# A change to a kernel

A Trainium2 kernel in raw Bass. Each change is traced through the code before it is run; then its result is given, and at the end why.

## The inputs

From the reference program:

~~~python
D_MODEL = 1024
BATCH = 1
SEQ = 1024
DEPTH = 1
CHUNK = 64
Q_BLOCK = 128
SB_HEAD_DIM = 64
SB_WIDTH = D_MODEL // 2
SB_HEADS = SB_WIDTH // SB_HEAD_DIM
GLA_HEADS = 4
GLA_K_WIDTH = D_MODEL // 4
GLA_V_WIDTH = D_MODEL // 2
GLA_KEY_DIM = GLA_K_WIDTH // GLA_HEADS
GLA_VAL_DIM = GLA_V_WIDTH // GLA_HEADS
GLA_RANK = 16
GLA_GATE_TEMP = 16.0
N_BRANCH = 2
EPS = 1e-6
IN_SPLITS = (SB_WIDTH, SB_WIDTH, SB_WIDTH, SB_WIDTH,
             GLA_K_WIDTH, GLA_K_WIDTH, GLA_V_WIDTH, GLA_V_WIDTH,
             GLA_RANK,
             D_MODEL, D_MODEL)
N_IN = 4 * SB_WIDTH + 2 * GLA_K_WIDTH + 2 * GLA_V_WIDTH + GLA_RANK + N_BRANCH * D_MODEL
kernel_name = "stickbreak_gla_gated_hybrid"
_drawn_inputs = setup_inputs
def setup_inputs(seed: int = 0) -> dict:
    key = jax.random.key(seed)
    ks = jax.random.split(key, 12)
    f32 = jnp.float32
    x = jax.random.normal(ks[0], (BATCH, SEQ, D_MODEL), f32)
    g_pre = 1.0 + 0.02 * jax.random.normal(ks[1], (DEPTH, D_MODEL), f32)
    w_in = jax.random.normal(ks[2], (DEPTH, D_MODEL, N_IN), f32) * D_MODEL ** -0.5
    b_gate = 0.01 * jax.random.normal(ks[3], (DEPTH, N_BRANCH * D_MODEL), f32)
    w_alpha_up = jax.random.normal(ks[4], (DEPTH, GLA_RANK, GLA_K_WIDTH), f32) * GLA_RANK ** -0.5
    b_alpha_up = 0.01 * jax.random.normal(ks[5], (DEPTH, GLA_K_WIDTH), f32)
    g_gla_norm = 1.0 + 0.02 * jax.random.normal(ks[6], (DEPTH, GLA_VAL_DIM), f32)
    w_o_sb = jax.random.normal(ks[7], (DEPTH, SB_WIDTH, D_MODEL), f32) * SB_WIDTH ** -0.5
    w_o_gla = jax.random.normal(ks[8], (DEPTH, GLA_V_WIDTH, D_MODEL), f32) * GLA_V_WIDTH ** -0.5
    w_out = jax.random.normal(ks[9], (DEPTH, D_MODEL, D_MODEL), f32) * D_MODEL ** -0.5
    g_final = 1.0 + 0.02 * jax.random.normal(ks[10], (D_MODEL,), f32)
    return {"x": x, "g_pre": g_pre, "w_in": w_in, "b_gate": b_gate,
            "w_alpha_up": w_alpha_up, "b_alpha_up": b_alpha_up, "g_gla_norm": g_gla_norm,
            "w_o_sb": w_o_sb, "w_o_gla": w_o_gla, "w_out": w_out, "g_final": g_final}
def setup_inputs(seed=0):
    import zlib
    import numpy as np
    out = dict(_drawn_inputs(seed))
    spreads = {}
    factors = {'g_pre': 3.721,
     'b_gate': 28.864,
     'b_alpha_up': 24.25,
     'g_gla_norm': 23.582,
     'g_final': 8.487}
    for name, (base, spread) in spreads.items():
        noise = np.random.default_rng([zlib.crc32(name.encode()), seed]).standard_normal(out[name].shape)
        drawn = base * np.exp(spread * noise) if base else spread * noise
        out[name] = __import__('jax').numpy.asarray(drawn.astype(out[name].dtype))
    for name, factor in factors.items():
        out[name] = (out[name] * factor).astype(out[name].dtype)
    return out
~~~

## The kernel

This version passes the check below. Parts that the changes do not touch are left out, as marked.

~~~python
from contextlib import ExitStack
import concourse.bass as bass
from concourse import mybir
ALU = mybir.AluOpType
ACT = mybir.ActivationFunctionType
F32 = mybir.dt.float32
F32R = mybir.dt.float32r
BF16 = mybir.dt.bfloat16
I32 = mybir.dt.int32
P = 128
HALF = 512
NEG = -1.0e30
EPS = 1e-6
D = 1024
SEQ = 1024
SBW = D // 2
HD = 64
GKW = D // 4
GVW = D // 2
DV = 128
CH = 64
RANK = 16
KT = D // P
ST = SEQ // P
PAIRS = SBW // P
NCH = SEQ // CH
COL_Q, COL_K, COL_V, COL_Z = 0, SBW, 2 * SBW, 3 * SBW
COL_GQ = 4 * SBW
COL_GK = COL_GQ + GKW
COL_GV = COL_GK + GKW
COL_GZ = COL_GV + GVW
COL_LR = COL_GZ + GVW
COL_GA = COL_LR + RANK
COL_GB = COL_GA + D
MM_HALF = KT * 3
STEPS = 18
SHARE = [12, 11, 10, 10, 10, 11, 12, 12] + [8, 9, 10, 11, 11, 12, 12, 12] + [7, 12]
assert sum(SHARE) == 8 * MM_HALF
STACK_STEPS = (9, 14, 17)
SECOND_STEPS = (1, 3, 4)
def plan_projection():
    work = [(j, h, k, p) for j in range(4) for h in range(2) for k in range(KT) for p in range(3)]
    steps, at = [], 0
    for share in SHARE:
        steps.append(work[at:at + share])
        at += share
    return steps
def plan_rounds():
    rounds = []
    for step in range(STEPS):
        if step in (1, 2):
            rounds.append(("v", step, step - 1))
        if 1 <= step <= 16:
            unit = step - 1
            blocks = unit % 8 + 1
            for b in range(0, blocks, 4):
                rounds.append(("w", step, unit, b, min(4, blocks - b)))
    return rounds
def mix(tile, items):
    total = 2 * MM_HALF
    place = [it[1] if isinstance(it, tuple) else (n + 1) * total // (len(items) + 1)
             for n, it in enumerate(items)]
    names = [it[0] if isinstance(it, tuple) else it for it in items]
    cuts = sorted(set(place + [0, MM_HALF, total]))
    events = []
    for a, b in zip(cuts, cuts[1:]):
        events += [name for name, at in zip(names, place) if at == a]
        events.append(("mm", tile, a, b))
        if b % MM_HALF == 0:
            events.append(("ev", tile, b // MM_HALF - 1))
    return events
def gla_events(hp):
    start = mix(0, [("alpha", 4), ("log1", 6), ("log2", MM_HALF)]) + ["decay", "end"]
    if hp == 0:
        return (["v0"] + start + mix(1, [("v1", 18), ("k0", 30), ("k1", 38)])
                + mix(2, [(f"kv{c}", 2 + 3 * c) for c in range(NCH - 1)])
                + mix(3, [(f"sc{r}", 2 + 3 * r) for r in range(4)] + [(f"o{r}", 18 + 8 * r) for r in range(4)])
                + ["norm"] + mix(4, [(f"out{r}", 26 + 5 * r) for r in range(4)]))
    return (start + mix(1, [("v0", 18), ("k0", 30), ("k1", 38)])
            + mix(2, [("v1", 5)] + [(f"kv{c}", 12 + 3 * c) for c in range(NCH - 4)])
            + mix(3, [(f"kv{NCH - 4 + c}", 3 * c) for c in range(3)] + [(f"sc{r}", 9 + 3 * r) for r in range(4)]
                  + [(f"o{r}", 24 + 6 * r) for r in range(4)])
            + ["norm", "gate", ("gm", 0, 24), ("gs", 0), ("gev", 0), ("gs", 1), ("gm", 24, 34), "out0", ("gs", 2),
               ("gm", 34, 38), "out1", ("gs", 3), ("gm", 38, 42), "out2", ("gm", 42, 48), ("gev", 1), "out3"])
def turn_numbers(hp):
    numbers, at = {}, 0
    for ev in gla_events(hp):
        if ev in ("v0", "v1", "k0", "k1") or isinstance(ev, str) and ev.startswith("out"):
            numbers[ev] = at
            at += 2 if ev[0] == "v" else 1
    return numbers
TURN = [turn_numbers(hp) for hp in range(2)]
ROUNDS = plan_rounds()
RPP = len(ROUNDS)
R0 = 2 * KT
LAST_ROUND = {r[2]: n for n, r in enumerate(ROUNDS) if r[0] == "w"}
def stickbreak_gla_hybrid(nc, x, g_pre, w_in, b_gate, w_alpha_up, b_alpha_up, g_gla_norm,
                          w_o_sb, w_o_gla, w_out, g_final, out):
    x_rows = x[0].rearrange("(t p) d -> t p d", p=P)
    out_rows = out[0].rearrange("(t p) d -> t p d", p=P)
    w_in_v = w_in[0].rearrange("(k p) c -> p k c", p=P)
    wo_sb_v = w_o_sb[0].rearrange("(k p) c -> p k c", p=P)
    wo_gla_v = w_o_gla[0].rearrange("(k p) c -> p k c", p=P)
    w_out_v = w_out[0].rearrange("(k p) c -> p k c", p=P)
    with ExitStack() as ctx:
        base = (nc.sbuf_base + 63) // 64 * 64
        K = 1024
        def at(name, kb, shape, dt=F32):
            return nc.alloc_sbuf_tensor_at(name, shape, dt, offset=base + int(kb * K))
        w_raw = at("w_raw", 0, [P, 2, KT, P])
        w_hi = at("w_hi", 8, [P, 2, KT, P], F32R)
        w_lo = at("w_lo", 16, [P, 2, KT, P], F32R)
        ident = at("ident", 24, [P, P])
        ident_bf = at("ident_bf", 24.5, [P, P], BF16)
        mask_neg = at("mask_neg", 24.75, [P, P], BF16)
        vec_rows = at("vec_rows", 25, [27, P])
        cols = at("cols", 25.5, [P, 27])
        scratch = at("scratch", 25.6875, [P, 1])
        stats = at("stats", 25.75, [P, 64])
        w_lr = at("w_lr", 26, [P, KT, 2 * RANK], F32R)
        w_up = at("w_up", 27, [2 * RANK, GKW])
        h_hi = at("h_hi", 28, [P, KT, SEQ], F32R)
        h_lo = at("h_lo", 60, [P, KT, SEQ], F32R)
        G = at("G", 92, [P, 8, SEQ])
        F = 124
        x_t = at("x_t", F, [P, ST, D])
        junk = at("junk", F + 32, [P, D])
        lr_raw = at("lr_raw", F + 36, [P, KT, RANK])
        wt_hi = [at("wt_hi0", 108, [P, 6, 256], F32R), at("wt_hi1", F + 8, [P, 8, 256], F32R)]
        wt_lo = [at("wt_lo0", 114, [P, 6, 256], F32R), at("wt_lo1", F + 16, [P, 8, 256], F32R)]
        stage_q = at("stage_q", F, [P, SEQ])
        stage_k = at("stage_k", F + 4, [P, SEQ])
        q_st = [at(f"q_st{e}", F + 24 + 4 * e, [P, SEQ], F32R) for e in range(2)]
        k_hi = [at(f"k_hi{e}", F + 32 + 4 * e, [P, SEQ], F32R) for e in range(2)]
        k_lo = [at(f"k_lo{e}", F + 40 + 4 * e, [P, SEQ], F32R) for e in range(2)]
        v_t = at("v_t", F + 48, [P, SEQ])
        v_st = at("v_st", F + 52, [P, 2, ST, P], F32R)
        surv = at("surv", F + 60, [P, 2, SEQ + 8])
        beta = at("beta", F + 68.125, [P, 2, SEQ])
        z_silu = at("z_silu", F + 76.25, [P, SEQ])
        z_sig = at("z_sig", 120, [P, HALF])
        o_low = at("o_low", 122, [P, 2, 256])
        reset = at("reset", F + 8, [P, SEQ])
        t12 = at("t12", F + 12, [P, 2, SEQ])
        t3 = at("t3", F + 20, [P, SEQ])
        q_dec = at("q_dec", F + 24, [P, SEQ])
        k_inv = at("k_inv", F + 28, [P, SEQ])
        k_end = at("k_end", F + 32, [P, ST, P])
        v_nat = at("v_nat", F + 36, [P, ST, 2 * DV])
        state = at("state", F + 52, [P, NCH, DV])
        sT = at("sT", F + 68, [P, 2, ST, P])
        gz = at("gz", F + 60, [P, 2, SEQ])
        gz_sig = at("gz_sig", F + 76, [P, HALF])
        mask4 = at("mask4", F + 78, [P, 4, P])
        lr_t = at("lr_t", F + 44, [2 * RANK, SEQ])
        o_nat = t12[:, :, :].rearrange("p a (b c) -> p a b c", b=ST)
        g_hi = at("g_hi", F, [P, 8, SEQ], F32R)
        g_lo = at("g_lo", F + 32, [P, 8, SEQ], F32R)
        gate = at("gate", F + 68, [P, 2, SEQ])
        gate_bias = at("gate_bias", F + 80.5, [P, 2, 2])
        y_g = [at("y_g0", F + 64, [P, 2, HALF]), at("y_g1", F + 76, [P, 2, HALF])]
        G_SLOT = [0, 1, 5, 6, 2, 3, 4, 7]
        mT = at("mT", 92, [P, KT, SEQ])
        wout_raw = at("wout_raw", 28, [P, KT, D])
        wout_hi = [at("wout_hi0", 60, [P, KT, HALF], F32R), at("wout_hi1", F, [P, KT, HALF], F32R)]
        wout_lo = [at("wout_lo0", 76, [P, KT, HALF], F32R), at("wout_lo1", F + 16, [P, KT, HALF], F32R)]
        x_res = at("x_res", F + 32, [P, 2, D])
        y_row = at("y_row", F + 40, [P, 2, D])
        y_out = at("y_out", F + 48, [P, 2, D])
        g_fin = at("g_fin", F + 56, [P, D])
        junk5 = at("junk5", F + 60, [P, D])
        g_fin_row = at("g_fin_row", F + 64, [1, D])
        def bank(name, n=1):
            return ctx.enter_context(nc.psum_tensor(name, [P, n * HALF], F32))
        pj = [bank("pj0"), bank("pj1")]
        tr = [bank("tr0"), bank("tr1")]
        sc = bank("sc", 2)
        ob = [bank("ob0"), bank("ob1")]
        tr4 = [tr[0], tr[1], ob[0], ob[1]]
        ring4 = [sc[:, 0:HALF], sc[:, HALF:2 * HALF], ob[0][:, :], ob[1][:, :]]
        def sem(name):
            return ctx.enter_context(nc.semaphore(name))
        const_done = sem("const_done")
        vec_loaded = sem("vec_loaded")
        vec_turned = sem("vec_turned")
        cols_ready = sem("cols_ready")
        x_loaded = [sem(f"x_loaded{t}") for t in range(ST)]
        sq_done = sem("sq_done")
        rstd_ready = sem("rstd_ready")
        x_normed = sem("x_normed")
        lr_loaded = sem("lr_loaded")
        lr_split = sem("lr_split")
        raw_loaded = [sem("raw_loaded0"), sem("raw_loaded1")]
        hi_done = sem("hi_done")
        lo_done = sem("lo_done")
        proj_ready = sem("proj_ready")
        proj_act = sem("proj_act")
        proj_free = sem("proj_free")
        stack_hi = sem("stack_hi")
        stack_ready = sem("stack_ready")
        scores_ready = sem("scores_ready")
        sig_done = sem("sig_done")
        scan_done = sem("scan_done")
        w_ready = sem("w_ready")
        tr_ready = sem("tr_ready")
        tr_act = sem("tr_act")
        tr_free = sem("tr_free")
        av_done = sem("av_done")
        o_copied = sem("o_copied")
        o_free = sem("o_free")
        g_done = sem("g_done")
        q4_ready = sem("q4_ready")
        q4_act = sem("q4_act")
        q4_free = sem("q4_free")
        act_step = sem("act_step")
        dve_step = sem("dve_step")
        bias_ready = sem("bias_ready")
        slot_seen = sem("slot_seen")
        gate_ready = sem("gate_ready")
        gate_free = sem("gate_free")
        y_ready = sem("y_ready")
        y_free = sem("y_free")
        m_ready = sem("m_ready")
        gs_hi = sem("gs_hi")
        gs_lo = sem("gs_lo")
        wout_loaded = [sem(f"wout_loaded{c}") for c in range(KT)]
        m0_hi = sem("m0_hi")
        m0_lo = sem("m0_lo")
        wout_h = sem("wout_h")
        wout_l = sem("wout_l")
        fin_loaded = sem("fin_loaded")
        fin_bc = sem("fin_bc")
        xr_loaded = [sem("xr_loaded0"), sem("xr_loaded1")]
        o5_ready = sem("o5_ready")
        o5_free = sem("o5_free")
        ss5 = sem("ss5")
# ... lines 237 to 241 left out
        BODY = {0: [("v", 1), ("z", 0), ("z", 1), ("q", 1), ("k", 1)],
                1: [("v", 2), ("v", 3), ("z", 2), ("z", 3)]}
        def bank_no(n):
            return 2 * n + (2 if n >= N3 else 0)
        BANK_LR = 2 * N3
        def body_tile(hp, j):
            return N3 + (5 if hp else 0) + j
        def body_col(kind, n):
            return {"v": COL_GV, "z": COL_GZ, "q": COL_GQ, "k": COL_GK}[kind] + P * n
        R3 = R0 + RPP * PAIRS
        R_BODY = 10
        Q_BODY = 2 + (NCH - 1) + 4 + 4
        def load_small(sp):
            sp.dma_start(vec_rows[0:8, :], g_pre[0].rearrange("(a p) -> a p", p=P)).then_inc(vec_loaded, 16)
            sp.dma_start(vec_rows[8:24, :], b_gate[0].rearrange("(a p) -> a p", p=P)).then_inc(vec_loaded, 16)
            sp.dma_start(vec_rows[24:26, :], b_alpha_up[0].rearrange("(a p) -> a p", p=P))\
                .then_inc(vec_loaded, 16)
            sp.dma_start(vec_rows[26:27, :], g_gla_norm).then_inc(vec_loaded, 16)
            for c in range(2):
                sp.dma_start(w_up[RANK * c:RANK * (c + 1), :], w_alpha_up[0]).then_inc(vec_loaded, 16)
        @block.sync
        def _(sp):
            def load_x(tiles):
                for t in tiles:
                    sp.dma_start(x_t[:, t, :], x_rows[t]).then_inc(x_loaded[t], 16)
            def load(n, col, slot):
                if not isinstance(n, int):
                    col = sp.snap(col)
                if not isinstance(n, int) or n >= 2:
                    sp.wait_ge(lo_done, n - 1)
                sp.dma_start(w_raw[:, slot, :, :], w_in_v[:, :, bass.ds(col, P)])\
                    .then_inc(raw_loaded[slot], 16)
# ... lines 274 to 310 left out
            def store(t):
                for e in range(2):
                    es = slice(HALF * e, HALF * e + HALF)
                    sp.wait_ge(y_done, 2 * t + e + 1)
                    sp.dma_start(out_rows[t][:, es], y_out[:, t % 2, es]).then_inc(stored[t % 2], 16)
            sp.wait_ge(m_ready, 2 * KT)
            sp.dma_start(g_fin_row[0:1, :], g_final.rearrange("(a d) -> a d", a=1)).then_inc(fin_loaded, 16)
            for t in range(ST):
                if t >= 2:
                    sp.wait_ge(o5_free, 2 * (t - 2) + 2)
                sp.dma_start(x_res[:, t % 2, :], x_rows[t]).then_inc(xr_loaded[t % 2], 16)
                if t >= 1:
                    store(t - 1)
            store(ST - 1)
            for s in stored:
                sp.wait_ge(s, 16 * ST)
        @block.gpsimd
        def _(pool):
# ... lines 329 to 351 left out
        def _(pe):
# ... lines 353 to 356 left out
            def turn_x(rounds):
                for r in rounds:
                    g, k = r // KT, r % KT
                    if r >= 4:
                        pe.wait_ge(tr_free, r - 3)
                    for t in range(4):
                        if k == 0:
                            pe.wait_ge(x_normed, 4 * g + t + 1)
                        mm = pe.transpose(tr4[r % 4][:, P * t:P * t + P],
                                          x_t[:, 4 * g + t, P * k:P * k + P], ident[:, :])
                    mm.then_inc(tr_ready, 1)
# ... lines 368 to 380 left out
            def half_tile(n, c, h):
                for k in range(KT):
                    for p in range(3):
                        projection(n, n % 2, c, c % 2, (h, k, p))
            turn_x(range(4))
            for k in range(KT):
                if k < 4:
                    turn_x([4 + k])
                for p in range(3):
                    projection(0, 0, 0, 0, (0, k, p))
            for m in range(MM_HALF):
                turn_x([KT + r for r in range(KT) if m == 13 + 11 * r // KT])
                projection(1, 1, 1, 1, (0, m // 3, m % 3))
# ... lines 394 to 438 left out
                    for n, r in enumerate(ROUNDS):
                        if r[0] == "w" and r[1] == step:
                            unit, b0, nb = r[2:]
                            pe.wait_ge(w_ready, 16 * i + unit + 1)
                            pe.wait_ge(tr_free, RPP * i + R0 + n - 1)
                            for b in range(nb):
                                mm = pe.transpose(tr[n % 2][:, P * b:P * b + P],
                                                  beta[:, unit % 2, P * (b0 + b):P * (b0 + b) + P], ident[:, :])
                            mm.then_inc(tr_ready, 1)
            with pe.Fori(0, PAIRS - 1) as i:
                pair(i)
            pair(PAIRS - 1)
            for h in range(2):
                pe.wait_ge(proj_free, BANK_LR + h - 1)
                for k in range(KT):
                    for part in (h_hi, h_lo):
                        mm = pe.matmul(pj[h][0:2 * RANK, :], w_lr[:, k, :], part[:, k, HALF * h:HALF * h + HALF],
                                       start=(k == 0 and part is h_hi), stop=(k == KT - 1 and part is h_lo))
                mm.then_inc(proj_ready, 1)
            def turn(n, src, first):
                pe.wait_ge(tr_free, n - 1)
                for b in range(4):
                    mm = pe.transpose(tr[n % 2][:, P * b:P * b + P], src[:, P * (first + b):P * (first + b) + P],
                                      ident[:, :])
                mm.then_inc(tr_ready, 1)
            def gate_product(slot, c0, m):
                h, k, p = m // MM_HALF, m % MM_HALF // 3, m % 3
                if k == 0 and p == 0:
                    pe.wait_ge(gate_free, c0 + h + 1)
                mm = pe.matmul(pj[h][:, :], (w_lo if p == 2 else w_hi)[:, slot, k, :],
                               (h_lo if p == 1 else h_hi)[:, k, HALF * h:HALF * h + HALF],
                               start=(k == 0 and p == 0), stop=(k == KT - 1 and p == 2))
                if k == KT - 1 and p == 2:
                    mm.then_inc(gate_ready, 1)
            def gate_tile(n, slot, c0):
                pe.wait_ge(lo_done, n + 1)
                for m in range(2 * MM_HALF):
                    gate_product(slot, c0, m)
            for hp in range(2):
                q0, r0 = Q_BODY * hp, R3 + R_BODY * hp
                for ev in gla_events(hp):
                    kind = ev if isinstance(ev, str) else ev[0]
                    if kind == "alpha":
                        for h in range(2):
                            q = q0 + h
                            pe.wait_ge(proj_free, BANK_LR + 2)
                            if q >= 4:
                                pe.wait_ge(q4_free, q - 3)
                            else:
                                pe.wait_ge(o_free, 2 + 8 * PAIRS)
                            pe.matmul(ring4[q % 4], w_up[:, P * hp:P * hp + P],
                                      lr_t[:, HALF * h:HALF * h + HALF], start=True, stop=True).then_inc(q4_ready, 1)
                    elif kind == "mm":
                        n = body_tile(hp, ev[1])
                        for m in range(ev[2], ev[3]):
                            h = m // MM_HALF
                            projection(n, n % 2, bank_no(n) + h, h, (h, m % MM_HALF // 3, m % 3))
                    elif kind in ("v0", "v1"):
                        j = int(kind[1])
                        n = 18 + j if hp == 0 else body_tile(1, j)
                        pe.wait_ge(proj_free, bank_no(n) + 2)
                        for r in range(2):
                            turn(r0 + TURN[hp][kind] + r, v_t[:, :], 4 * r)
                    elif kind in ("k0", "k1"):
                        r = int(kind[1])
                        pe.wait_ge(dve_step, 7 * hp + 7)
                        turn(r0 + TURN[hp][kind], t3[:, :], 4 * r)
                    elif kind.startswith("kv"):
                        c = int(kind[2:])
                        q, row, b = q0 + 2 + c, CH * (c % 2), c // 2
                        if c == 0:
                            pe.wait_ge(tr_free, r0 + 6)
                        if q >= 4:
                            pe.wait_ge(q4_free, q - 3)
                        pe.matmul(ring4[q % 4][:, 0:2 * DV], k_end[row:row + CH, b, :], v_nat[row:row + CH, b, :],
                                  start=True, stop=True).then_inc(q4_ready, 1)
                    elif kind.startswith("sc"):
                        r = int(kind[2:])
                        q, e, b0 = q0 + 2 + NCH - 1 + r, r % 2, 4 * (r // 2)
                        pe.wait_ge(q4_free, q - 3)
                        for b in range(b0, b0 + 4):
                            mm = pe.matmul(ring4[q % 4][:, P * (b - b0):P * (b - b0) + P],
                                           k_inv[HD * e:HD * e + HD, P * b:P * b + P],
                                           q_dec[HD * e:HD * e + HD, P * b:P * b + P], start=True, stop=True)
                        mm.then_inc(q4_ready, 1)
                    elif kind in ("o0", "o1", "o2", "o3"):
                        r = int(kind[1])
                        q, e, b0 = q0 + 2 + NCH - 1 + 4 + r, r % 2, 4 * (r // 2)
                        pe.wait_ge(q4_free, q0 + 2 + NCH - 1 + r + 1)
                        for b in range(b0, b0 + 4):
                            o = ring4[q % 4][:, P * (b - b0):P * (b - b0) + P]
                            pe.matmul(o, sT[:, e, b, :], v_nat[:, b, DV * e:DV * e + DV], start=True, stop=False,
                                      skip_group_check=True)
                            for cc in range(2):
                                s0 = P * b + CH * cc
                                mm = pe.matmul(o[CH * cc:CH * cc + CH, :], q_dec[HD * e:HD * e + HD, s0:s0 + CH],
                                               state[HD * e:HD * e + HD, 2 * b + cc, :], start=False,
                                               stop=(cc == 1), skip_group_check=True)
                        mm.then_inc(q4_ready, 1)
                    elif kind == "gm":
                        for m in range(ev[1], ev[2]):
                            if m == 0:
                                pe.wait_ge(lo_done, N4 + 1)
                            if m % MM_HALF == 0:
                                pe.wait_ge(proj_free, bank_no(N4) - 1 + m // MM_HALF)
                            gate_product(N4 % 2, 0, m)
                    elif kind.startswith("out"):
                        r = int(kind[3])
                        pe.wait_ge(rstd_ready, ST + 2 * hp + 2)
                        turn(r0 + 6 + r, o_nat[:, r // 2, :, :].rearrange("p b q -> p (b q)"), 4 * (r % 2))
            pe.wait_ge(q4_free, 2 * Q_BODY)
            def merge(jj, last):
                for u in range(2):
                    n = 6 * jj + N4 + 3 * u
                    c0 = 8 * jj + 4 * u
                    gate_tile(n + 1, (N4 + 3 * u + 1) % 2, c0 + 2)
                    slot = (N4 + 3 * u + 2) % 2
                    pe.wait_ge(lo_done, n + 3)
                    for h in range(2):
                        for br in range(2):
                            pe.wait_ge(gs_lo, 4 * br + 4)
                            pe.wait_ge(y_free, c0 + 2 * h + br + 1)
                            for k in range(4 * br, 4 * br + 4):
                                for p in range(3):
                                    mm = pe.matmul(ring4[2 * h + br], (w_lo if p == 2 else w_hi)[:, slot, k, :],
                                                   (g_lo if p == 1 else g_hi)[:, G_SLOT[k], HALF * h:HALF * h + HALF],
                                                   start=(k == 4 * br and p == 0), stop=(k == 4 * br + 3 and p == 2))
                            mm.then_inc(y_ready, 1)
                    if not (last and u == 1):
                        gate_tile(n + 3, (N4 + 3 * u + 3) % 2, c0 + 4)
            with pe.Fori(0, KT // 2 - 1) as jj:
                merge(jj, False)
            merge(KT // 2 - 1, True)
            for t in range(ST):
                slot = (N5 + t) % 2
                if t:
                    pe.wait_ge(lo_done, N5 + t)
                for e in range(2):
                    c = 2 * t + e
                    if c >= 4:
                        pe.wait_ge(o5_free, c - 3)
                    else:
                        pe.wait_ge(y_free, 4 * KT + c + 1)
                    for k in range(KT):
                        if t == 0 and k % 2 == 0:
                            pe.wait_ge(wout_l, 4 * e + k // 2 + 1)
                        if c == 0 and k in (0, KT - 1):
                            pe.wait_ge(m0_lo, 2 if k else 1)
                        for p in range(3):
                            mm = pe.matmul(ring4[c % 4], (w_lo if p == 2 else w_hi)[:, slot, k, :],
                                           (wout_lo if p == 1 else wout_hi)[e][:, k, :],
                                           start=(k == 0 and p == 0), stop=(k == KT - 1 and p == 2))
                    mm.then_inc(o5_ready, 1)
        @block.scalar
        def _(act):
            act.sem_inc(sig_done, 1)
            act.sem_inc(gate_free, 2)
            act.wait_ge(const_done, 1)
            act.wait_ge(cols_ready, 1)
            act.activation(scratch[:, :], stats[:, 63:64], ACT.Sqrt)
            def row_norms(tiles):
                for t in tiles:
                    act.wait_ge(x_loaded[t], 16)
                    if t:
                        act.wait_ge(sq_done, 2 * t)
                    act.activation(junk[:, :], x_t[:, t, :], ACT.Square, accum_out=stats[:, t:t + 1])\
                        .then_inc(sq_done, 1)
                    act.wait_ge(sq_done, 2 * t + 1)
                    act.activation(stats[:, 8 + t:9 + t], stats[:, t:t + 1], ACT.Sqrt,
                                   bias=stats[:, 63:64], scale=1.0 / D).then_inc(sq_done, 1)
            def h_high(rounds):
                for r in rounds:
                    g, k = r // KT, r % KT
                    act.wait_ge(tr_ready, r + 1)
                    act.activation(h_hi[:, k, HALF * g:HALF * g + HALF], tr4[r % 4][:, :], ACT.Copy,
                                   scale=cols[:, k:k + 1]).then_inc(tr_act, 1)
            def high_part(n, slot, loads, done_sem, done):
                act.wait_ge(raw_loaded[slot], 16 * loads)
                if done is not None:
                    act.wait_ge(done_sem, done)
                act.activation(w_hi[:, slot, :, :], w_raw[:, slot, :, :], ACT.Copy).then_inc(hi_done, 1)
            def stage(dst, c, h, bank):
                act.wait_ge(proj_ready, c + 1)
                act.activation(dst[:, HALF * h:HALF * h + 256], pj[bank][:, 0:256], ACT.Copy).then_inc(proj_act, 1)
            def stack(e, part):
                own, other = slice(HD * e, HD * e + HD), slice(HD * (1 - e), HD * (1 - e) + HD)
                if part == 0:
                    act.activation(q_st[e][own, :], stage_q[own, :], ACT.Copy).then_inc(stack_hi, 1)
                else:
                    act.activation(k_hi[e][own if part == 1 else other, :], stage_k[own, :], ACT.Copy)\
                        .then_inc(stack_hi, 1)
            row_norms(range(4))
            high_part(0, 0, 1, None, None)
            high_part(1, 1, 1, None, None)
            act.wait_ge(cols_ready, 3)
            h_high(range(KT))
            row_norms(range(4, ST))
            stage(stage_q, 0, 0, 0)
            h_high(range(KT, R0))
            stage(stage_k, 1, 0, 1)
            stage(stage_q, 2, 1, 0)
            high_part(2, 0, 2, proj_ready, 3)
            stage(stage_k, 3, 1, 1)
            act.wait_ge(proj_free, 4)
            for part in range(3):
                stack(0, part)
            stage(v_t, 4, 0, 0)
            high_part(3, 1, 2, proj_ready, 4)
            stage(v_t, 5, 1, 1)
            act.wait_ge(lr_loaded, 16)
            act.activation(w_lr[:, :, 0:RANK], lr_raw[:, :, :], ACT.Copy).then_inc(lr_split, 1)
            act.wait_ge(lr_split, 2)
            def pair(i, last):
                plan = plan_projection()
                dsts = [None, stage_q, stage_k, v_t]
                act.activation(scratch[:, :], stats[:, 63:64], ACT.Sigmoid)
                for step in range(STEPS):
                    if step < 16:
                        keys = (step % 8 + 1) * P
                        act.wait_ge(scores_ready, 16 * i + step + 1)
                        act.activation(surv[:, step % 2, 0:keys], sc[:, 0:keys], ACT.Sigmoid, scale=-HD ** -0.5)
                        act.activation(beta[:, step % 2, 0:keys], sc[:, 0:keys], ACT.Sigmoid, scale=HD ** -0.5)\
                            .then_inc(sig_done, 1)
                    for n, r in enumerate(ROUNDS):
                        if r[0] == "v" and r[1] == step:
                            act.wait_ge(tr_ready, RPP * i + R0 + n + 1)
                            act.activation(v_st[:, :, 4 * r[2]:4 * r[2] + 4, 0:HD],
                                           tr[n % 2][:, :].rearrange("p (b e d) -> p e b d", d=HD, e=2),
                                           ACT.Copy).then_inc(tr_act, 1)
                    if step in SECOND_STEPS:
                        stack(1, SECOND_STEPS.index(step))
                    if step in STACK_STEPS and not last:
                        part = STACK_STEPS.index(step)
                        act.wait_ge(proj_free, 8 * i + (12 if part else 10))
                        stack(0, part)
                    for j, h, k, p in plan[step]:
                        if k < KT - 1 or p < 2:
                            continue
                        c = 8 * i + 6 + 2 * j + h
                        if h == 0:
                            high_part(None, j % 2, 2 * i + 3 + j // 2, proj_ready, 8 * i + 6 + 2 * j)
                        if j == 0:
                            act.wait_ge(proj_ready, c + 1)
                            if h == 1:
                                act.wait_ge(proj_free, c)
                            act.activation(z_sig[:, :], pj[h][:, :], ACT.Sigmoid).then_inc(proj_act, 1)
                        else:
                            act.wait_ge(stack_ready, 6 * i + 6)
                            stage(dsts[j], c, h, h)
                    if step >= 3 and step % 2:
                        gg = (step - 3) // 2
                        e = gg // 4
                        act.wait_ge(av_done, 8 * i + gg + 1)
                        act.activation(o_low[HD * e:HD * e + HD, gg % 2, :], ob[gg % 2][HD:P, 0:256],
                                       ACT.Copy).then_inc(o_copied, 1)
                    for n, r in enumerate(ROUNDS):
                        if r[0] == "w" and r[1] == step:
                            unit, b0, nb = r[2:]
                            g = unit % 8 // 2
                            act.wait_ge(tr_ready, RPP * i + R0 + n + 1)
                            act.activation(wt_hi[g % 2][:, b0:b0 + nb, P * (unit % 2):P * (unit % 2) + P],
                                           tr[n % 2][:, 0:P * nb].rearrange("p (b q) -> p b q", q=P),
                                           ACT.Copy).then_inc(tr_act, 1)
            with act.Fori(0, PAIRS - 1) as i:
                pair(i, False)
            pair(PAIRS - 1, True)
            act.wait_ge(o_free, 2 + 8 * PAIRS)
            act.wait_ge(g_done, 8 * PAIRS)
            for h in range(2):
                act.wait_ge(proj_ready, BANK_LR + h + 1)
                act.activation(lr_t[:, HALF * h:HALF * h + 256], pj[h][0:2 * RANK, 0:256], ACT.Copy)\
                    .then_inc(proj_act, 1)
            def gz_sigmoid(c, h):
                act.wait_ge(proj_ready, c + 1)
                act.wait_ge(proj_free, c)
                act.activation(gz_sig[:, :], pj[h][:, :], ACT.Sigmoid).then_inc(proj_act, 1)
            def body_evacuate(hp, j, h):
                n = body_tile(hp, j)
                kind, m = BODY[hp][j]
                c = bank_no(n) + h
                if kind == "z":
                    gz_sigmoid(c, h)
                elif kind == "v":
                    stage(v_t, c, h, h)
                else:
                    act.wait_ge(dve_step, 7 * hp + 7)
                    stage(stage_q if kind == "q" else stage_k, c, h, h)
                if h == 0:
                    m1 = n + 1
                    high_part(m1, m1 % 2, m1 // 2 + 1, proj_ready, bank_no(m1 - 2) + 2)
            def copy_round(n, dst):
                act.wait_ge(tr_ready, n + 1)
                act.activation(dst, tr[n % 2][:, 0:256].rearrange("p (b d) -> p b d", d=P), ACT.Copy)\
                    .then_inc(tr_act, 1)
            def split_g(k):
                act.activation(g_hi[:, G_SLOT[k], :], G[:, k, :], ACT.Copy).then_inc(gs_hi, 1)
            def gate_half(g, h, jj, off):
                c = 8 * jj + 4 * off + 2 * g + h
                act.wait_ge(gate_ready, c + 1)
                act.activation(gate[:, g, HALF * h:HALF * h + HALF], pj[h][:, :], ACT.Sigmoid,
                               bias=gate_bias[:, off % 2, g:g + 1]).then_inc(gate_free, 1)
            def gate_a_ahead(jj, off):
                for g in range(2):
                    act.activation(gate_bias[:, off % 2, g:g + 1], cols[:, bass.ds(2 * jj + 8 + 8 * g + off, 1)],
                                   ACT.Copy).then_inc(bias_ready, 1)
                act.wait_ge(bias_ready, 4 * jj + 2 * off + 2)
                high_part(None, (N4 + 3 * off + 1) % 2, 3 * jj + (N4 + 3 * off + 1) // 2 + 1, y_ready,
                          8 * jj + 4 * off + 1)
                act.wait_ge(y_free, 8 * jj + 4 * off + 4)
            t1, t2 = t12[:, 0, :], t12[:, 1, :]
            for hp in range(2):
                q0, s0, d0, r0 = Q_BODY * hp, 5 * hp, 7 * hp, R3 + R_BODY * hp
                bias = cols[:, 24 + hp:25 + hp]
                for ev in gla_events(hp):
                    kind = ev if isinstance(ev, str) else ev[0]
                    if kind == "alpha":
                        if hp:
                            act.wait_ge(tr_ready, r0)
                        for h in range(2):
                            act.wait_ge(q4_ready, q0 + h + 1)
                            act.activation(t1[:, HALF * h:HALF * h + HALF], ring4[(q0 + h) % 4], ACT.Abs,
                                           bias=bias).then_inc(q4_act, 1)
                    elif kind == "log1":
                        act.wait_ge(q4_act, (2 + 4) * hp + 2)
                        act.activation(t1, t1, ACT.Exp, scale=-1.0).then_inc(act_step, 1)
                        act.wait_ge(act_step, s0 + 1)
                        act.activation(t1, t1, ACT.Ln, bias=1.0).then_inc(act_step, 1)
                    elif kind == "log2":
                        act.wait_ge(dve_step, d0 + 2)
                        act.activation(t2, t1, ACT.Exp, scale=1.0 / 16).then_inc(act_step, 1)
                        act.activation(t3[:, :], t1, ACT.Exp, scale=-1.0 / 16).then_inc(act_step, 1)
                    elif kind == "decay":
                        act.wait_ge(dve_step, d0 + 6)
                        act.activation(t2, t2, ACT.Exp, scale=1.0 / 16).then_inc(act_step, 1)
                    elif kind == "ev":
                        body_evacuate(hp, ev[1], ev[2])
                    elif kind in ("v0", "v1"):
                        j = int(kind[1])
                        for r in range(2):
                            copy_round(r0 + TURN[hp][kind] + r, v_nat[:, 4 * r:4 * r + 2, DV * j:DV * j + DV])
                    elif kind in ("k0", "k1"):
                        r = int(kind[1])
                        copy_round(r0 + TURN[hp][kind], k_end[:, 4 * r:4 * r + 2, :])
                    elif kind in ("o0", "o1", "o2", "o3"):
                        r = int(kind[1])
                        q, e, b0 = q0 + 2 + NCH - 1 + 4 + r, r % 2, 4 * (r // 2)
                        act.wait_ge(q4_ready, q + 1)
                        if r >= 2:
                            act.wait_ge(q4_act, 6 * hp + 2 + r - 1)
                        for b in range(4):
                            sq = P * (4 * (r % 2) + b)
                            a = act.activation(t3[:, sq:sq + P], ring4[q % 4][:, P * b:P * b + P], ACT.Square,
                                               accum_out=stats[:, 16 + 8 * e + b0 + b:17 + 8 * e + b0 + b])
                        a.then_inc(q4_act, 1)
                    elif kind == "norm":
                        act.wait_ge(q4_act, 6 * hp + 6)
                        act.activation(stats[:, 32:48], stats[:, 16:32], ACT.Sqrt, bias=stats[:, 63:64],
                                       scale=1.0 / DV).then_inc(sq_done, 1)
                    elif kind == "gate":
                        gate_a_ahead(0, 0)
                    elif kind == "gev":
                        gate_half(0, ev[1], 0, 0)
                    elif kind == "gs":
                        split_g(ev[1])
            act.wait_ge(tr_free, R3 + 2 * R_BODY)
            for k in range(4, 8):
                split_g(k)
            def merge(jj, last):
                for u in range(2):
                    gate_half(1, 0, jj, u)
                    act.wait_ge(lr_loaded, 32 * jj + 16 * u + 32)
                    high_part(None, (N4 + 3 * u + 2) % 2, 3 * jj + (N4 + 3 * u + 2) // 2 + 1, gate_ready,
                              8 * jj + 4 * u + 2)
                    gate_half(1, 1, jj, u)
                    if not (last and u == 1):
                        high_part(None, (N4 + 3 * u + 3) % 2, 3 * jj + (N4 + 3 * u + 3) // 2 + 1, gate_ready,
                                  8 * jj + 4 * u + 4)
                        gate_a_ahead(jj, u + 1)
                        for h in range(2):
                            gate_half(0, h, jj, u + 1)
            with act.Fori(0, KT // 2 - 1) as jj:
                merge(jj, False)
            merge(KT // 2 - 1, True)
            def split_m(t):
                slot = (N5 + t) % 2
                if t >= 2:
                    act.wait_ge(o5_ready, 2 * (t - 2) + 2)
                act.activation(w_hi[:, slot, :, :], mT[:, :, P * t:P * t + P], ACT.Copy).then_inc(hi_done, 1)
            def split_m0(part):
                ks = slice(0, KT - 1) if part == 0 else slice(KT - 1, KT)
                act.wait_ge(m_ready, 2 * KT - 2 + 2 * part)
                act.activation(w_hi[:, N5 % 2, ks, :], mT[:, ks, 0:P], ACT.Copy).then_inc(m0_hi, 1)
            split_m0(0)
            for c in range(KT):
# ... lines 833 to 837 left out
                act.activation(wout_hi[e][:, kk:kk + 2, :], wout_raw[:, kk:kk + 2, HALF * e:HALF * e + HALF],
                               ACT.Copy).then_inc(wout_h, 1)
            for t in range(ST):
                if t + 1 < ST:
                    split_m(t + 1)
                act.wait_ge(o5_free, 2 * t + 2)
# ... lines 844 to 849 left out
        def _(dve):
# ... lines 851 to 854 left out
            def norm_rows(tiles):
                for t in tiles:
                    dve.wait_ge(sq_done, 2 * t + 2)
                    dve.reciprocal(stats[:, 8 + t:9 + t], stats[:, 8 + t:9 + t]).then_inc(rstd_ready, 1)
                    dve.wait_ge(rstd_ready, t + 1)
                    dve.tensor_scalar(x_t[:, t, :], x_t[:, t, :], stats[:, 8 + t:9 + t], None, ALU.mult)\
                        .then_inc(x_normed, 1)
            def low_part(n, slot):
                dve.wait_ge(hi_done, n + 1)
                dve.tensor_tensor(w_lo[:, slot, :, :], w_raw[:, slot, :, :], w_hi[:, slot, :, :].bitcast(F32),
                                  ALU.subtract).then_inc(lo_done, 1)
            def h_low(rounds):
                for r in rounds:
                    g, k = r // KT, r % KT
                    hs = slice(HALF * g, HALF * g + HALF)
                    dve.wait_ge(tr_act, r + 1)
                    dve.scalar_tensor_tensor(out=h_lo[:, k, hs], in0=tr4[r % 4][:, :], scalar=cols[:, k:k + 1],
                                             in1=h_hi[:, k, hs].bitcast(F32), op0=ALU.mult, op1=ALU.subtract)\
                        .then_inc(tr_free, 1)
            def stage(dst, c, h, bank):
                dve.wait_ge(proj_act, c + 1)
                dve.tensor_copy(dst[:, HALF * h + 256:HALF * h + HALF], pj[bank][:, 256:HALF]).then_inc(proj_free, 1)
            def stack(e, part, done):
                own, other = slice(HD * e, HD * e + HD), slice(HD * (1 - e), HD * (1 - e) + HD)
                dve.wait_ge(stack_hi, done + 1)
                if part == 0:
                    dve.tensor_tensor(q_st[e][other, :], stage_q[own, :], q_st[e][own, :].bitcast(F32),
                                      ALU.subtract).then_inc(stack_ready, 1)
                else:
                    dve.tensor_tensor(k_lo[e][own if part == 1 else other, :], stage_k[own, :],
                                      k_hi[e][own, :].bitcast(F32), ALU.subtract).then_inc(stack_ready, 1)
# ... lines 886 to 891 left out
            low_part(1, 1)
            norm_rows(range(4, ST))
            stage(stage_q, 0, 0, 0)
            h_low(range(KT, R0))
# ... lines 896 to 907 left out
            def pair(i, last):
                plan = plan_projection()
                dsts = [None, stage_q, stage_k, v_t]
                for step in range(STEPS):
# ... lines 912 to 927 left out
                    if step in SECOND_STEPS:
                        part = SECOND_STEPS.index(step)
                        stack(1, part, 6 * i + 3 + part)
                    if step in STACK_STEPS and not last:
                        part = STACK_STEPS.index(step)
                        stack(0, part, 6 * i + 6 + part)
                    for j, h, k, p in plan[step]:
# ... lines 935 to 987 left out
            def copy_round(n, act_no, dst):
                dve.wait_ge(tr_act, act_no + 1)
                dve.tensor_copy(dst, tr[n % 2][:, 256:HALF].rearrange("p (b d) -> p b d", d=P)).then_inc(tr_free, 1)
            def split_g(k):
                dve.wait_ge(gs_hi, k + 1)
                dve.tensor_tensor(g_lo[:, G_SLOT[k], :], G[:, k, :], g_hi[:, G_SLOT[k], :].bitcast(F32),
                                  ALU.subtract).then_inc(gs_lo, 1)
            t1, t2 = t12[:, 0, :], t12[:, 1, :]
            by_chunk = t1.rearrange("p (c s) -> p c s", s=CH)
            for hp in range(2):
# ... lines 998 to 1000 left out
                for ev in gla_events(hp):
# ... lines 1002 to 1065 left out
                    elif kind == "norm":
                        dve.wait_ge(sq_done, 2 * ST + hp + 1)
                        dve.reciprocal(stats[:, 32:48], stats[:, 32:48]).then_inc(rstd_ready, 1)
                        dve.wait_ge(rstd_ready, ST + 2 * hp + 1)
                        o_flat = o_nat.rearrange("p e b q -> p (e b) q")
                        dve.wait_ge(q4_free, Q_BODY * (hp + 1))
# ... lines 1072 to 1090 left out
            def split_m0(part):
                ks = slice(0, KT - 1) if part == 0 else slice(KT - 1, KT)
                dve.wait_ge(m0_hi, part + 1)
                dve.tensor_tensor(w_lo[:, N5 % 2, ks, :], mT[:, ks, 0:P], w_hi[:, N5 % 2, ks, :].bitcast(F32),
                                  ALU.subtract).then_inc(m0_lo, 1)
            def wout_low(c):
                e, kk = c // 4, 2 * (c % 4)
                dve.wait_ge(wout_h, c + 1)
                dve.tensor_tensor(wout_lo[e][:, kk:kk + 2, :], wout_raw[:, kk:kk + 2, HALF * e:HALF * e + HALF],
                                  wout_hi[e][:, kk:kk + 2, :].bitcast(F32), ALU.subtract).then_inc(wout_l, 1)
# ... lines 1101 to 1128 left out
            def split_m(t):
                slot = (N5 + t) % 2
                dve.wait_ge(hi_done, N5 + t)
                dve.tensor_tensor(w_lo[:, slot, :, :], mT[:, :, P * t:P * t + P], w_hi[:, slot, :, :].bitcast(F32),
                                  ALU.subtract).then_inc(lo_done, 1)
# ... lines 1134 to 1137 left out
            dve.wait_ge(fin_bc, 1)
            for t in range(ST):
                if t + 1 < ST:
                    split_m(t + 1)
                dve.wait_ge(xr_loaded[t % 2], 16 * (t // 2 + 1))
# ... lines 1143 to 1158 left out
_INS = ["x", "g_pre", "w_in", "b_gate", "w_alpha_up", "b_alpha_up", "g_gla_norm",
        "w_o_sb", "w_o_gla", "w_out", "g_final"]
def kernel(**inputs):
# ... lines 1162 to 1166 left out
    for name in _INS:
        a = np.ascontiguousarray(inputs[name])
        arrays[f"in_{name}"] = a
        args.append(nc.dram_tensor(f"in_{name}", a.shape, mybir.dt.from_np(a.dtype), kind="ExternalInput").ap())
    args.append(nc.dram_tensor("out_y", (1, SEQ, D), F32, kind="ExternalOutput").ap())
# ... lines 1172 to 1175 left out
~~~

## The check

Each version is built for the chip and then run in the instruction-level simulator with its race detector on. The run must end, and the outputs must be finite and agree with the reference within bounds. A version can fail by a data race, a semaphore race, a deadlock, NaN or inf, wrong values, a read of memory that it has not written, or a refusal by the build. The simulator fills memory that was never written with NaN and refuses most reads of bytes that still belong to an earlier tile. The race detector takes semaphore waits and drains, with what follows from them, as order. Queue order serves between TensorE's matmuls and transposes, except in the row-tile case below; on another engine it does not order a compute instruction's write after an earlier compute instruction's read, whatever the distance. It also counts as data races, when nothing orders them, two engines on one PSUM bank and 32-partition quadrant, reads included; two matmuls from different row tiles of one tiling mode into one bank and quadrant; and two Pool instructions in which different Q7 cores both read or both write the same 16 partitions, the cores being counted from each operand's start partition. A wait on an engine's compute instruction covers its earlier compute instructions. Most reads of SBUF or PSUM bytes last written under another tensor's name are refused, padding included.

## Change 1, to the kernel above

~~~diff
--- before.py
+++ after.py
@@ -34,10 +34,11 @@
 COL_GB = COL_GA + D
 MM_HALF = KT * 3
 STEPS = 18
-SHARE = [12, 11, 10, 10, 10, 11, 12, 12] + [8, 9, 10, 11, 11, 12, 12, 12] + [7, 12]
+SHARE = [13, 12, 11, 11, 11, 11, 11, 12] + [8, 8, 8, 9, 9, 10, 12, 16] + [10, 10]
 assert sum(SHARE) == 8 * MM_HALF
 STACK_STEPS = (9, 14, 17)
 SECOND_STEPS = (1, 3, 4)
+assert sum(SHARE[:STACK_STEPS[0]]) >= 4 * MM_HALF and sum(SHARE[:STACK_STEPS[1]]) >= 6 * MM_HALF
 def plan_projection():
     work = [(j, h, k, p) for j in range(4) for h in range(2) for k in range(KT) for p in range(3)]
     steps, at = [], 0
@@ -631,8 +632,10 @@
             high_part(0, 0, 1, None, None)
             high_part(1, 1, 1, None, None)
             act.wait_ge(cols_ready, 3)
-            h_high(range(KT))
-            row_norms(range(4, ST))
+            h_high(range(4))
+            row_norms([4])
+            h_high(range(4, KT))
+            row_norms(range(5, ST))
             stage(stage_q, 0, 0, 0)
             h_high(range(KT, R0))
             stage(stage_k, 1, 0, 1)
~~~

### Trace

1. The hunks.
   - Hunk 1 changes `SHARE`, which sets how many of the 192 projection products fall in each of the 18 steps. It touches `proj_ready`, `proj_act`, `proj_free`, `pj[0]`, `pj[1]`, `z_sig`, `z_silu`, the `w_hi` slots and `hi_done`. It also adds an assert on the prefix sums.
   - Hunk 2 moves ACT's norm of x tile 4 between `h_high` rounds 3 and 4. It touches `x_loaded[4]`, `junk`, `stats` columns 4 and 12, `sq_done` and `tr_act`.

2. The sums. New groups: 13+12+11+11+11+11+11+12 = 92, 8+8+8+9+9+10+12+16 = 80, 10+10 = 20. The total is 192 = 8*24, so the old assert holds. `SHARE[:9]` gives 100 >= 96. `SHARE[:14]` gives 92+52 = 144 >= 144. Both new asserts hold.

3. The step in which each (j, h) ends. New running sums: 13, 25, 36, 47, 58, 69, 80, 92, 100, 108, 116, 125, 134, 144, 156, 172, 182, 192. The ends at 24, 48, 72, 96, 120, 144, 168, 192 fall in steps 1, 4, 6, 8, 11, 13, 15, 17. Old sums: 12, 23, 33, 43, 53, 64, 76, 88, 96, 105, 115, 126, 137, 149, 161, 173, 180, 192, which give steps 2, 4, 6, 8, 11, 13, 15, 17. Only (0, 0) moves, from step 2 to step 1.

4. Can ACT's stacks block? At step 9, `stack(0, 0)` waits `proj_free` 8i+10, which needs c = 8i+9 (j=1, h=1) staged in step 8; it is. At step 14 the wait is 8i+12, which needs c = 8i+11 staged by step 13; product 144 is the last of step 13. In ACT and DVE the plan loop of step 13 precedes the stack of step 14. The margin is exact but sufficient. For the overwrite of `q_st[0]`, ACT has already passed `scores_ready` for unit 8 at step 8, and that covers unit 7's reads.

5. ACT at step 1, pair i. It runs `high_part(None, 0, 2 * i + 3, proj_ready, 8 * i + 6)` and then waits `proj_ready` 8i+7. For i=0 that is tile 4 in slot 0, load 3, with the earlier six banks done. PE emits the increment in its own step 1. The printed w round of step 1 needs `tr_free` 16+RPP*i, which belongs to the previous rounds, and `w_ready` 16i+1, neither of which needs ACT's step-1 plan. Product 24 (h=1) now starts in step 1 on `pj[1]`, so bank c = 8i+5 must be evacuated; DVE does that at step 17 of the previous pair, or before the pairs. No cycle appears. PE's lines 368 to 380 and 394 to 438, `projection` among them, are left out.

6. `z_sig` and `z_silu`. Could the earlier write hit a live reader? DVE reads the previous `z_sig` h=1 by step 4 of the previous pair, and ACT has since waited `proj_free` past it at step 9 and step 14. `z_silu` is harder: its last read, for group 7, belongs near step 17 of the previous pair, and DVE queue order does not order a write after a read. Formerly PE's `w_ready` 16i+1 wait at the end of step 1 stood ahead of the increment; now that wait comes after it.

7. Following that up: DVE must itself order unit 0's scan before the w computation, because the Trainium skill says DRAIN does not make a same-engine read-after-write safe. `scan_done` is the semaphore named for this, and lines 912 to 927 precede the plan loop. A self-wait on the new pair's scan would cover every earlier DVE instruction, the old `z_silu` reads included, before the step-1 write. Those lines are not printed, so this remains the residual doubt. Nothing printed contradicts it.

8. Consumers of the moved tile. The `z_silu` halves are ready at steps 1 and 4; output groups start at step 3 and reach the second half at group 2, step 7. `high_part` for tile 4i+4 comes earlier than before and is needed at product 48, in step 4. The 16 products of step 15 end only one tile, as before.

9. Hunk 2, counts. After tiles 0 to 3, `sq_done` is 8. `row_norms([4])` waits `sq_done` 8, Square makes it 9, then comes the wait for 9, and Sqrt makes it 10. Tile 5 waits for 10, and tile 7 ends at 16. All these increments are ACT's, in the same sequence, so DVE's wait of 2t+2 meets the same instruction. `junk` is rewritten only after such a wait. `stats` columns 4 and 12 are disjoint from columns 8 to 11, which DVE handles for tiles 0 to 3.

10. Hunk 2, deadlock. ACT now needs `x_loaded[4]` with `tr_act` at 4. Could SP hold x tile 4 behind a weight load? `load(2)` waits `lo_done` 1. PE's first projection comes after only `turn_x([4])`, so `low_part(0)` cannot depend on later rounds. Only a position behind `load(3)` (`lo_done` 2) could hurt, and lines 274 to 310 are left out. DVE's `norm_rows(range(4, ST))` keeps its place, and x tile 4 is written only after `sq_done` 10. `tr_act` still counts rounds in order.

11. No printed line fails. The riskiest new access is DVE's earlier `z_silu` write at step 1, expected to be closed by DVE's self-wait on the scan. Second is the exact 144 at step 14, closed by the new assert. The forecast is a pass.

Verdict before the run: it passes the check (chance of passing: 85 in 100).

### Result

The version passed the check.

## Why change 1 passed

A near version deadlocked:

~~~text
DeadlockException: Deadlock detected!
simulate(): machine quiescent with 25 timeline(s) still parked — deadlock:
  core 0 I-1174: parked on SemWait { wait: SyncWait { sync_type: semaphore, id: 123, ant_name: Some("proj_free"), wait_mode: sem_ge_reg, wait_value: None, wait_reg: Some("PE_tmp_1171") }, receive_overhead_ns: 29 }
  core 0 I-344: parked on SemWait { wait: SyncWait { sync_type: semaphore, id: 136, ant_name: Some("g_done"), wait_mode: sem_ge_imm, wait_value: Some(32), wait_reg: None }, receive_overhead_ns: 35 }
[cut]
~~~

From that version to this one:

~~~diff
--- before.py
+++ after.py
@@ -35,8 +35,9 @@
 MM_HALF = KT * 3
 STEPS = 18
-SHARE = [13, 12, 11, 11, 11, 11, 11, 12] + [7, 8, 8, 9, 9, 10, 13, 16] + [10, 10]
+SHARE = [13, 12, 11, 11, 11, 11, 11, 12] + [8, 8, 8, 9, 9, 10, 12, 16] + [10, 10]
 assert sum(SHARE) == 8 * MM_HALF
 STACK_STEPS = (9, 14, 17)
 SECOND_STEPS = (1, 3, 4)
+assert sum(SHARE[:STACK_STEPS[0]]) >= 4 * MM_HALF and sum(SHARE[:STACK_STEPS[1]]) >= 6 * MM_HALF
 def plan_projection():
     work = [(j, h, k, p) for j in range(4) for h in range(2) for k in range(KT) for p in range(3)]
~~~

The change could most easily break at `stack(0, part)` in step 14. On ACT that stack stands before the plan loop of its step and waits `proj_free` 8i+12. The increment comes from DVE's stage of c = 8i+11, which needs ACT's own stage of that bank. That stage runs in the step holding product 143 (counted from 0).

The passing `SHARE[:14]` is 92+8+8+8+9+9+10 = 144, so product 143 falls in step 13 and the wait can be met. `SHARE[:9]` is 100, which covers the 96 that the step 9 stack needs. The added assert states both bounds.

In the near version `SHARE[:14]` is 92+7+8+8+9+9+10 = 143. Product 143 falls in step 14, and ACT waits in the stack for an evacuation that it would issue later in the same step. The rule comes from the code: a wait must not stand ahead of the same queue's instruction that leads to its increment.

The message shows a parked register-valued `proj_free` wait with `PE_tmp_1171`, and another wait for `g_done` 32. ACT's wait is not in the printed part, so the chain is likely: PE would park before reusing `pj[1]` for c = 8i+13, since c = 8i+11 is never freed.

On a chip. No chip run of this version is shown, and a pass in the simulator leaves that open.

The trace in hindsight. Step 4 decided it: "product 144 is the last of step 13", and "The margin is exact but sufficient". The near version, one product short, deadlocked.

Step 8 has a false detail: "The 16 products of step 15 end only one tile". They are products 156 to 171 counted from 0 and end only the h=0 half of j=3, at 167; that tile ends in step 17.

Steps 5, 6, 7 and 10 rested partly on left-out lines. The pass settles for the checker that the earlier `z_silu` write is ordered and that the earlier wait for x tile 4 does not block. Which line orders the write stays unprinted; step 7's self-wait is a guess.

To carry over. When work is redistributed over the steps of a software pipeline, recount the prefix sums against each fixed-step wait, and check that the same queue's evacuation feeding that wait falls in an earlier step; here one product made the difference.
